# A change to a kernel

A Trainium2 kernel in raw Bass for eight cores. Each change is traced through the code before it is run; then its result is given, and at the end why.

## The inputs

From the reference program:

~~~python
D_MODEL = 1024
BATCH = 4
SEQ = 4096
DEPTH = 1
CONV_DIM = D_MODEL
CONV_GROUPS = 8
CONV_K = 3
MLSTM_HEADS = 4
MLSTM_DQK = 128
MLSTM_DV = 256
MLSTM_DIM = MLSTM_HEADS * MLSTM_DV
CHUNK = 128
D_FF = 2816
N_MOD = 6
EPS = 1e-6
IN_SIZES = (CONV_DIM, CONV_DIM, CONV_DIM,
            MLSTM_HEADS * MLSTM_DQK, MLSTM_HEADS * MLSTM_DQK,
            MLSTM_DIM, MLSTM_DIM, MLSTM_HEADS, MLSTM_HEADS,
            D_MODEL, D_MODEL)
N_IN = 3 * CONV_DIM + 2 * MLSTM_HEADS * MLSTM_DQK + 2 * MLSTM_DIM + 2 * MLSTM_HEADS + 2 * D_MODEL
F_GATE_OFFSET = 3 * CONV_DIM + 2 * MLSTM_HEADS * MLSTM_DQK + 2 * MLSTM_DIM + MLSTM_HEADS
kernel_name = "hybrid_conv_mlstm_adaln_block"
def setup_inputs(seed: int = 0) -> dict:
    key = jax.random.key(seed)
    ks = jax.random.split(key, 20)
    f32 = jnp.float32
    nrm = lambda k, shape, scale: jax.random.normal(k, shape, f32) * scale
    b_in = nrm(ks[6], (DEPTH, N_IN), 0.01)
    f_bias = jnp.linspace(3.0, 6.0, MLSTM_HEADS, dtype=f32)
    b_in = b_in.at[:, F_GATE_OFFSET:F_GATE_OFFSET + MLSTM_HEADS].add(f_bias)
    return {
        "x": nrm(ks[0], (BATCH, SEQ, D_MODEL), 1.0),
        "c": nrm(ks[1], (BATCH, D_MODEL), 1.0),
        "w_ada": nrm(ks[2], (DEPTH, D_MODEL, N_MOD * D_MODEL), 0.5 * D_MODEL ** -0.5),
        "b_ada": nrm(ks[3], (DEPTH, N_MOD * D_MODEL), 0.01),
        "g_norm_mix": 1.0 + nrm(ks[4], (DEPTH, D_MODEL), 0.05),
        "w_in": nrm(ks[5], (DEPTH, D_MODEL, N_IN), D_MODEL ** -0.5),
        "b_in": b_in,
        "conv_mix_w": nrm(ks[7], (DEPTH, CONV_K, CONV_DIM), CONV_K ** -0.5),
        "mlstm_head_g": 1.0 + nrm(ks[8], (DEPTH, MLSTM_HEADS, MLSTM_DV), 0.05),
        "w_proj_conv": nrm(ks[9], (DEPTH, CONV_DIM, D_MODEL), CONV_DIM ** -0.5),
        "w_proj_mlstm": nrm(ks[10], (DEPTH, MLSTM_DIM, D_MODEL), MLSTM_DIM ** -0.5),
        "w_out": nrm(ks[11], (DEPTH, D_MODEL, D_MODEL), D_MODEL ** -0.5),
        "g_norm_ffn": 1.0 + nrm(ks[12], (DEPTH, D_MODEL), 0.05),
        "w_up": nrm(ks[13], (DEPTH, D_MODEL, 2 * D_FF), D_MODEL ** -0.5),
        "conv_ffn_w": nrm(ks[14], (DEPTH, CONV_K, D_FF), CONV_K ** -0.5),
        "w_down": nrm(ks[15], (DEPTH, D_FF, D_MODEL), D_FF ** -0.5),
        "g_final": 1.0 + nrm(ks[16], (D_MODEL,), 0.05),
    }
~~~

## The kernel

This version passes the check below. Parts that the changes do not touch are left out, as marked.

~~~python
import numpy as np
import concourse.bass as bass
import concourse.mybir as mybir
from concourse.bass_utils import run_bass_kernel_spmd
from contextlib import ExitStack
F32 = mybir.dt.float32
BF16 = mybir.dt.bfloat16
AF = mybir.ActivationFunctionType
ALU = mybir.AluOpType
AX = mybir.AxisListType
D = 1024
DFF = 2816
# ... lines 13 to 17 left out
NPF = 16
# ... lines 19 to 29 left out
          [(C0 + i * 128, 128, 3072 + i * 128) for i in range(8)]]
TBS = [[(C0 - HAL, 512), (C0 - HAL + 512, 258), (C0 - HAL + 770, 258)], [(C0, 512), (C0 + 512, 512)]]
GROUPS = {"f": [[[0, 1, 2], [3, 4, 5], [6, 7, 8]], [[0, 1, 2, 3], [4, 5, 6, 7]]],
          "h2": [[[0, 1], [2, 3], [4, 5], [6, 7], [8]], [[0, 1], [2, 3], [4, 5], [6, 7]]]}
NCH = [9, 8]
T0S = [C0 - HAL, C0]
# ... lines 36 to 41 stand in the diff
    return next(g for g, cs in enumerate(GROUPS[kind][st]) if c in cs)
def chunks_in(st, t0, n):
    return [c for c, (a, p, _) in enumerate(CHUNKS[st]) if a < t0 + n and t0 < a + p]
def groups_in(kind, st, t0, n):
    return sorted({group_of(kind, st, c) for c in chunks_in(st, t0, n)})
def blocks_in(st, c):
# ... lines 48 to 53 left out
def mix_orders(st):
    nb, nch = len(TBS[st]), NCH[st]
    fill, at, t = [], {}, 0.0
# ... lines 57 to 63 left out
    for c in range(nch):
        unit("v", c)
        if c == 0:
            fill.append((t, ("G5", st)))
# ... lines 68 to 73 left out
    for j in range(8):
        if st == 0 and j in ADA_AT:
            fill.append((t, ("ada", ADA_AT[j])))
# ... lines 77 to 86 left out
    for c in range(nch):
        m = max(first + c * period, at["v", c, 1] + 3.0)
        late = max(m + 15.0, gates_done + 3.0 + 2.0 * c)
        mem += [(m, ("S", c)), (m + 1.0, ("K", c)), (m + 4.0, ("X", c, 0)), (m + 4.01, ("X", c, 1)), (m + 7.0, ("P", c, 0)), (m + 8.0, ("P", c, 1)),
                (late, ("D", c, 0)), (late + 1.0, ("D", c, 1))]
    pe = [x for _, x in sorted(fill + mem, key=lambda e: e[0])]
    us = {"S": 0.3, "K": 0.3, "X": 0.45, "P": 0.25, "D": 0.25, "v": 1.71, "G5": 0.1, "ada": 2.0}
# ... lines 94 to 97 left out
    act = [(when[x], ("ev",) + x) for x in pe if x[0] in ("o", "x", "gc", "X", "G5")]
    dve = [(when[x], ("ev",) + x) for x in pe if x[0] in ("v", "S", "K", "P", "D", "c", "b", "G5", "ada")]
# ... lines 100 to 109 left out
    order = lambda v: [x for _, x in sorted(v, key=lambda e: e[0])]
    return pe, order(act), order(dve)
MIX = [mix_orders(0), mix_orders(1)]
FSEQ_PE = [("G1", 2), ("G2", 2), ("G3", 2), ("G5", 2), ("M", 0), ("M", 1), ("k", 0, 0), ("k", 1, 0), ("gs", 0), ("k", 2, 0), ("k", 3, 0),
           ("k", 0, 1), ("k", 1, 1), ("k", 2, 1), ("k", 3, 1)]
# ... lines 115 to 121 stand in the diff
        [("G0", 1), ("q", 0), ("G1", 1), ("q", 1), ("G2", 1), ("q", 2), ("G3", 1), ("q", 3), ("G4", 1), ("k", 0), ("k", 1), ("k", 2), ("k", 3)]]
NGC = {0: 9, 1: 8, 2: NPF}
PASSES = [[(0, None), (1, 0), (2, 1), (3, 2), (4, 3)], [(5, 4), (6, 5), (7, 6), (0, 7)]]
OUT_PE = [[("out", 0), ("out", 1), ("out", 2), ("out", 3), ("tr", 0), ("out", 4), ("out", 5), ("tr", 1), ("out", 6), ("out", 7), ("tr", 2), ("out", 8)],
          [("out", 0), ("out", 1), ("out", 2), ("out", 3), ("tr", 0), ("out", 4), ("out", 5), ("tr", 1), ("out", 6), ("out", 7), ("tr", 2)]]
OUT_ACT = [[("sq", 0), ("sq", 1), ("sq", 2), ("sq", 3), ("tr", 0), ("sq", 4), ("sq", 5), ("tr", 1), ("sq", 6), ("sq", 7), ("tr", 2), ("sq", 8)],
           [("sq", 0), ("sq", 1), ("sq", 2), ("sq", 3), ("tr", 0), ("sq", 4), ("sq", 5), ("tr", 1), ("sq", 6), ("sq", 7), ("tr", 2)]]
OUT_DVE = [[("out", 0), ("xn", 0), ("out", 1), ("out", 2), ("xn", 1), ("out", 3), ("xn", 2), ("tr", 0), ("out", 4), ("xn", 3), ("out", 5), ("xn", 4),
            ("tr", 1), ("out", 6), ("xn", 5), ("out", 7), ("xn", 6), ("tr", 2), ("out", 8), ("xn", 7), ("xn", 8)],
           [("out", 0), ("out", 1), ("xn", 0), ("out", 2), ("xn", 1), ("out", 3), ("xn", 2), ("tr", 0), ("out", 4), ("xn", 3), ("out", 5), ("xn", 4),
            ("tr", 1), ("out", 6), ("xn", 5), ("out", 7), ("xn", 6), ("tr", 2), ("xn", 7)]]
# ... lines 133 to 137 left out
def weight_tiles():
    out = {}
    for n in (2, 3):
        out["ada", n] = ("w_ada", n * TW, 8, 512)
    out["k", 0] = ("w_in", IN_K, 8, 512)
    for n in (0, 1):
        out["ada", n] = ("w_ada", n * TW, 8, 512)
    for st in range(2):
# ... lines 146 to 152 left out
        for h in range(2):
            for nm, o in (("x", IN_X), ("c", IN_C), ("b", IN_B)):
                out[nm, st, h] = ("w_in", o + h * TW, 8, 512)
            if st == 0:
                for n in (4 + 2 * h, 5 + 2 * h):
                    out["ada", n] = ("w_ada", n * TW, 8, 512)
        for h in range(2):
            out["gc", st, h] = ("w_in", IN_GC + h * TW, 8, 512)
            out["pc", st, h] = ("w_proj_conv", h * TW, 8, 512)
            if st == 0 and h == 0:
                out["ada", 10] = ("w_ada", 10 * TW, 8, 512)
# ... lines 164 to 188 left out
    def up(self, fam, *key, n=1):
        self.total[fam] = self.total.get(fam, 0) + n
        self.value[(fam,) + key] = self.total[fam]
        return self.sem(fam), n
    def at(self, fam, *key):
        return self.sem(fam), (1 if self.known is None else self.known[(fam,) + key])
# ... lines 195 to 200 left out
class Banks:
    def __init__(self, known):
        self.known, self.at, self.held, self.n, self.kept = known, {}, {}, 0, set()
    def _own(self, b, name, freed):
        before = self.held.get(b)
# ... lines 206 to 212 left out
        self.at[name] = b
# ... lines 214 to 219 left out
        self.at[name] = b
# ... lines 221 to 223 left out
        self.at[name] = b
        return b, self._own(b, name, freed)
    def of(self, name):
        return 0 if self.known is None else self.known[name]
class Slots:
# ... lines 229 to 235 left out
    def free(self, key, *behind):
        self.order.append((key, behind))
# ... lines 238 to 243 left out
def build(known):
    nc = bass.Bass("TRN2", target_bir_lowering=False)
    K = Ctx()
    K.nc = nc
    dram = lambda name, shape, kind="ExternalInput": nc.dram_tensor(name, list(shape), F32, kind=kind).ap()
    K.dr = {n: dram(n, s) for n, s in (
        ("xin", [4096, D]), ("pcol", [128, NPC]), ("bada_row", [1, 2048]), ("b_row", [1, 1536]), ("g_final", [1, D]),
        ("w_gate", [128, 64]), ("w_ada", [128, 12 * TW]), ("w_in", [128, 16 * TW]), ("w_proj_conv", [128, 2 * TW]),
        ("w_proj_mlstm", [128, 2 * TW]), ("w_out", [128, 2 * TW]), ("w_up_a", [128, 8 * DFF]), ("w_up_g", [128, 8 * DFF]),
        ("w_down", [128, 2 * 22 * 512]))}
    K.dr["y"] = dram("y", [2048, D], kind="ExternalOutput")
    with ExitStack() as es:
        K.T = Tally(nc, es, known and known["sem"])
        K.P = Banks(known and known["bank"])
        K.S = Slots(known and known["slot"])
# ... lines 259 to 264 left out
    return nc, {"sem": K.T.value, "bank": K.P.at, "slot": K.S.order}
# ... lines 266 to 269 left out
    K.identb = sb("identb", [128, 128], BF16)
    K.identf = sb("identf", [128, 128])
    K.maskf = sb("maskf", [128, 128])
    K.onesf = sb("onesf", [128, 128])
    K.onesb = sb("onesb", [128, 128], BF16)
    K.pcol = sb("pcol_t", [128, NPC])
    K.modc = sb("modc", [128, 48])
    K.G1 = sb("G1", [128, 8])
    K.G2 = sb("G2", [128, 8])
    K.bqs = sb("bqs", [128, 4])
    K.scol = sb("scol", [128, 8], BF16)
    K.scolbc = sb("scolbc", [128, 8, 128], BF16)
    K.wgate = sb("wgate", [128, 8, 8], BF16)
    K.gt1bc = sb("gt1bc", [128, D], BF16)
    K.gt2bc = sb("gt2bc", [128, D], BF16)
    K.gfinbc = sb("gfinbc", [128, D])
    K.bvbc = sb("bvbc", [128, D], BF16)
    K.C32 = sb("C32", [128, 4, 257])
    K.Cb = sb("Cb", [128, 4, 257], BF16)
    K.mcarry = sb("mcarry", [1, 4])
    K.uhalo = sb("uhalo", [128, 8, 2])
    K.ahalo = sb("ahalo", [128, NFF, 2])
    K.wslot = [sb(f"wslot{i}", [128, 8, 512], BF16) for i in range(NSLOT)]
    K.xt = [sb(f"xt{i}", [128, D])[:] for i in range(2)]
    K.xnb = [sb(f"xnb{i}", [128, D], BF16) for i in range(4)]
    K.sqj = sb("sqj", [128, D], BF16)
    K.stat = sb("stat", [128, 3 * 72])
    K.sml = [sb(f"sml{i}", [128, 12]) for i in range(2)]
    K.gmt = {n: sb("gm_" + n, [128, 64]) for n in ("abs", "e", "logf", "alpha", "b", "tmp", "wG", "sold", "dmin", "wGp", "wGpr")}
    K.gmr = {n: sb("gr_" + n, [1, 72]) for n in ("arow", "grow", "mb", "mp", "sold")}
    K.acol = sb("gm_acol", [128, 1])
    K.graw = sb("graw", [128, 16, 8])
    K.graws = sb("graws", [128, 9, 8])
    K.grow8 = sb("grow8", [128, 8])
    K.psum = es.enter_context(nc.psum_tensor("psum", [128, 8, 512], F32))
# ... lines 305 to 310 left out
    def at(region, o, shape, dt=F32):
        n = 1
        for s_ in shape[1:]:
            n *= s_
        b0 = off[region] + o
        if dt == BF16:
            v = flat[0:shape[0], b0 // 4:b0 // 4 + n // 2].bitcast(BF16)
        else:
            v = flat[0:shape[0], b0 // 4:b0 // 4 + n]
        if len(shape) == 3:
            v = v.rearrange("p (a b) -> p a b", b=shape[2])
        elif len(shape) == 4:
            v = v.rearrange("p (a b c) -> p a b c", b=shape[2], c=shape[3])
        return v
    K.hT = at("A", 0, [128, 8, NTP], BF16)
    K.sgoT = at("B", 0, [128, 8, NTP], BF16)
    K.qT = at("C", 0, [128, 4, NTP], BF16)
    K.kT = at("C", 8320, [128, 4, NTP], BF16)
    K.zT = at("C", 0, [128, 8, NTP], BF16)
    K.ktok = at("D", 0, [128, 9, 512], BF16)
    K.vaug = at("D", 9216, [128, 9, 4, 257], BF16)
    K.ycT = at("E", 0, [128, 8, NTP], BF16)
    K.x1 = at("D", 0, [128, 8, D])
    K.xt = K.xt + [at("C", i * 4096, [128, D]) for i in range(4)] + [at("A", i * 4096, [128, D]) for i in range(3)]
    K.xs = at("F", 0, [128, NTP])
    K.u = at("F", 4160, [128, NTP + 2])
    K.t3 = at("F", 8336, [128, NTP])
    K.sgf = [at("F", 0, [128, NTP]), at("F", 8336, [128, NTP])]
    K.Sm = [at("F", 12512 + i * 1024, [128, 4, 128], BF16) for i in range(2)]
    K.Xs = at("F", 14560, [128, 4, 257])
    K.sg = [at("F", i * 2080, [128, NTP], BF16) for i in range(2)]
    K.zc = [at("F", 4160 + i * 4160, [128, NTP]) for i in range(2)]
    K.badabc = at("F", 18688, [128, 512])
    K.act = ([at("B", j * 2080, [128, NTP], BF16) for j in range(8)] + [at("C", j * 2080, [128, NTP], BF16) for j in range(8)]
             + [at("F", j * 2080, [128, NTP], BF16) for j in range(6)])
    K.as_ = [at("F", 12480 + i * 4168, [128, NTP + 2]) for i in range(2)]
    K.t3f = [at("E", 16640 - 8320 + i * 4160, [128, NTP]) for i in range(2)]
    K.xnp = [at("D", i * 2048, [128, D], BF16) for i in range(13)] + [at("E", i * 2048, [128, D], BF16) for i in range(3)]
    K.kwp = at("B", 0, [128, 16, 512], BF16)
    K.hTp = [at("F", i * 8192, [128, 8, 512], BF16) for i in range(2)]
    K.MT = at("F", 0, [128, 8, 512], BF16)
    K.nsb = at("F", 16384, [128, 512])
    K.shn = [at("F", 18432 + i * 2048, [128, 512]) for i in range(2)]
    K.bkbc = at("E", 3 * 2048, [128, 512], BF16)
    K.shbc = at("E", 3 * 2048 + 1024, [128, 8, 128], BF16)
    K.rmsb = at("F", 16384, [128, NPF, 128], BF16)
    K.xnb = [t[:] for t in K.xnb] + [at("F", 8192 + i * 2048, [128, D], BF16) for i in range(4)] + [at("E", 9216, [128, D], BF16)]
# ... lines 358 to 361 left out
    K.wv = wv
    K.row = lambda n, c, w=1: K.gmr[n][0:1, c * 4:(c + w) * 4]
    names = ([("p", c) for c in range(NPF)] + [("f", st, i) for st in range(2) for i in range(NCH[st])]
             + [("h2", st, c) for st in range(2) for c in range(NCH[st])] + [("y", st, c) for st in range(2) for c in range(8)])
    K.stat_of = {n: i * 3 for i, n in enumerate(names)}
# ... lines 367 to 369 left out
    K.xnb_of, K.xnb_before, held = {}, {}, {}
    for name, i in seq:
        K.xnb_of[name] = i
        K.xnb_before[name] = held.get(i)
        held[i] = name
    K.xt_of, K.xt_before, held = {}, {}, {0: ("f", 0, 3), 1: ("f", 0, 4)}
    for n, name in enumerate([("r", 0, 0)] + [("f", 1, c) for c in range(8)]):
        K.xt_of[name] = n % 2
        K.xt_before[name] = held.get(n % 2)
# ... lines 379 to 384 left out
    kind, st, c = name
# ... lines 386 to 390 left out
def pe_program(K):
    pe, T, P, S, psum = K.nc.tensor, K.T, K.P, K.S, K.psum
# ... lines 393 to 402 left out
    def ada_cols(n):
        w = weights(("ada", n))
        b, olds = P.take(("ada", n), "dve_out")
        freed(olds)
        for cb in range(4):
            for k in range(8):
                ins = pe.matmul(psum[:, b, cb:cb + 1], lhsT=w[:, k, cb * 128:(cb + 1) * 128], rhs=K.scol[:, k:k + 1], start=(k == 0), stop=(k == 7))
        ins.then_inc(*T.up("psum", "ada", n))
    def ada_bcast(n):
# ... lines 412 to 416 left out
        ins.then_inc(*T.up("psum", "ada", n))
    def ada(n):
# ... lines 419 to 446 left out
    def unit_h(kind, name, st, key, col0, freed_by, blocks=None):
# ... lines 448 to 452 left out
    def prefix_keys(c):
# ... lines 454 to 464 left out
        ins.then_inc(*T.up("psum", "kp", c))
# ... lines 466 to 470 left out
        ins.then_inc(*T.up("psum", "gp", c))
    def shift_rows():
        pe.wait_ge(*T.at("shbc", 1))
        for k in range(8):
            ins = pe.matmul(psum[:, 7, NPF * 8:NPF * 8 + 8], lhsT=K.shbc[:, k, :], rhs=K.wgate[:, k, :], start=(k == 0), stop=(k == 7))
        ins.then_inc(*T.up("psum", "row8"))
        w = weights(("k", 0))
        b, olds = P.take(("row",), "dve_out")
        freed(olds)
        for k in range(8):
            ins = pe.matmul(psum[:, b, :], lhsT=K.shbc[:, k, :], rhs=w[:, k, :], start=(k == 0), stop=(k == 7))
        ins.then_inc(*T.up("psum", "row"))
# ... lines 483 to 492 left out
    def gate_step(kind, st):
# ... lines 494 to 512 left out
        elif kind == "G5":
# ... lines 514 to 516 left out
            pe.matmul(psum[:, b4, 0:ng], lhsT=K.onesf[0:1, :], rhs=K.row("mp", 0, NGC[st]), start=True, stop=True).then_inc(*T.up("psum", "g4", st))
            if st < 2:
# ... lines 519 to 521 left out
                pe.matmul(psum[:, b5, 0:ng], lhsT=K.onesf[0:1, :], rhs=K.row("sold", 0, NGC[st]), start=True, stop=True).then_inc(*T.up("psum", "g5", st))
# ... lines 523 to 528 left out
        P.kept = set(took.values())
# ... lines 530 to 545 left out
        P.kept = set()
# ... lines 547 to 590 left out
    def mem_A(st, c):
# ... lines 592 to 597 left out
        ins.then_inc(*T.up("psum", "S", st, c))
# ... lines 599 to 694 left out
        for kind, c in OUT_PE[st]:
# ... lines 696 to 712 left out
    def up(st):
        nb = len(TBS[st])
        for kind, j, part in UPSEQ[st]:
            if kind == "tr":
                h2_group(st, j)
                continue
            blocks = (range(1), range(1, nb), range(nb))[part]
            key = ("u" + kind, st, j // 4)
            unit_h("h2", key[:1] + (st, j), st, key, (j % 4) * 128, "act_out" if kind == "a" else "dve_out", blocks)
            if part > 0 and (j % 4 == 3 or j == NFF - 1):
                S.free(key, "psum", *key[:1], st, j, nb - 1)
    def down(st):
        main = [c for c in range(NCH[st]) if CHUNKS[st][c][1] == 128]
        for i in range(2):
# ... lines 727 to 739 left out
            for s in range(3):
                S.free(("dn", st, i, s), "psum", "dn", st, i, main[-1])
    pe.wait_ge(*T.at("scol", 0))
    for n in (2, 3):
        ada_cols(n)
        S.free(("ada", n), "psum", "ada", n)
    P.keep(7, ("gp",), "dve_out")
# ... lines 747 to 750 left out
    for g, cs in enumerate(PGROUPS):
        for c in cs:
            if 0 < g < len(PGROUPS) - 1 and c in cs[-2:]:
                prefix_group(g + 1, cs[-2:].index(c))
            prefix_keys(c)
# ... lines 756 to 765 stand in the diff
            front(0, i)
        elif kind == "gs":
            stage_gates(0)
        elif kind == "M":
            prefix_state(PASSES[i], FRONT_M if i == 1 else {})
# ... lines 771 to 774 left out
    S.free(("k", 0), "psum", "k", 0, 3, 2)
    for st in range(2):
        if st == 1:
            stage_gates(1)
        for kind, i in KSEQ[st]:
            if kind in "qk":
                unit_h("f", (kind, st, i), st, (kind, st), i * 128, "act_out")
                if i == 3:
                    S.free((kind, st), "psum", kind, st, 3, len(TBS[st]) - 1)
# ... lines 784 to 792 left out
def act_program(K):
    act, T, P, psum, pcol, modc = K.nc.scalar, K.T, K.P, K.psum, K.pcol, K.modc
# ... lines 795 to 800 left out
    def transp(tag, dst, col0, n, G, sh0):
        two = tag[0] == "h2"
        for k in range(8):
# ... lines 804 to 806 left out
            b, c = P.of(("tr",) + tag + (last,)), 256 if two and k % 2 else 0
            act.activation(out=dst[:, k, col0:col0 + n], in_=psum[:, b, c:c + n], func=AF.Identity, bias=modc[:, sh0 + k:sh0 + k + 1],
                           scale=G[:, k:k + 1])._wait_ge(*T.at("psum", "tr", *tag, last)).then_inc(*T.up("act_out", "tr", *tag, k))
    def prefix_group(g):
        n = sum(XSEQ[c][1] for c in PGROUPS[g])
        if g >= 2:
            act.wait_ge(*T.at("psum", "gp", PGROUPS[g - 2][-1]))
        for k in (0, 3, 6):
            act.activation(out=K.hTp[g % 2][:, k, 0:n], in_=psum[:, P.of(("tr", "p", g, k)), 0:n], func=AF.Identity, scale=K.G1[:, k:k + 1])._wait_ge(
# ... lines 816 to 825 left out
    def evac(name, st, i, out, func, **kw):
        t0, n = TBS[st][i]
        act.activation(out=out[:, t0:t0 + n], in_=psum[:, P.of(name + (i,)), 0:n], func=func, **kw)._wait_ge(*T.at("psum", *name, i)).then_inc(*T.up("act_out", *name, i))
# ... lines 829 to 834 left out
    def gate_step(kind, st):
# ... lines 836 to 840 left out
        elif kind == "G1":
            act.activation(out=gr["grow"][:, 0:ng], in_=psum[0:1, P.of(("g1", st)), 0:ng], func=AF.Copy)._wait_ge(*T.at("psum", "g1", st)).then_inc(*T.up("act_out", "g1", st))
        elif kind == "G3":
            act.activation(out=gr["arow"][:, 0:ng], in_=psum[0:1, P.of(("g3", st)), 0:ng], func=AF.Copy)._wait_ge(*T.at("psum", "g3", st)).then_inc(*T.up("act_out", "g3", st))
        elif kind == "G4" and st < 2:
            act.activation(out=K.row("sold", 0, NGC[st]), in_=K.row("sold", 0, NGC[st]), func=AF.Exp)._wait_ge(*T.at("gate", "sold_in", st)).then_inc(*T.up("gate_act", "sold", st))
        elif kind == "G5":
# ... lines 848 to 850 left out
            act.activation(out=gm["sold"][:, 0:ng], in_=psum[:, P.of(("g5", st)), 0:ng], func=AF.Copy)._wait_ge(*T.at("psum", "g5", st)).then_inc(*T.up("act_out", "g5", st))
            act.activation(out=gm["wG"][:, 0:ng], in_=gm["tmp"][:, 0:ng], func=AF.Exp)._wait_ge(*T.at("gate", "tmp", st)).then_inc(*T.up("wG", st))
            act.activation(out=gm["dmin"][:, 0:ng], in_=gm["b"][:, 0:ng], func=AF.Exp, scale=-1.0)._wait_ge(*T.at("dve_out", "g4", st)).then_inc(*T.up("dmin", st))
    def prefix_state(accs):
        for _, fb in accs:
            if fb is None:
                act.activation(out=K.nsb, in_=psum[:, P.of(("Mn",)), :], func=AF.Copy)._wait_ge(*T.at("psum", "Mn")).then_inc(*T.up("act_out", "Mn"))
# ... lines 858 to 862 left out
    def need(*evs):
        for ev in evs:
            if T.new("act", ev):
                act.wait_ge(*ev)
# ... lines 867 to 965 left out
    def up(st):
        nb = len(TBS[st])
        for kind, j, part in UPSEQ[st]:
            if kind == "tr":
                h2_group(st, j)
            elif kind == "a":
                up_a(st, j, (range(1), range(1, nb), range(nb))[part])
# ... lines 973 to 989 left out
    for kind, i, *part in FSEQ_ACT:
# ... lines 991 to 993 left out
        elif kind == "f":
            if i == 0:
                act.wait_ge(*T.at("xn", "f", 0, 2))
# ... lines 997 to 999 left out
        elif kind == "k":
            if (i, part) == (0, [0]):
                act.wait_ge(*T.at("xn", "f", 0, 8))
# ... lines 1003 to 1020 left out
def dve_program(K):
# ... lines 1022 to 1029 left out
    def ada_cols(n):
        dve.tensor_tensor(out=modc[:, n * 4:n * 4 + 4], in0=psum[:, P.of(("ada", n)), 0:4], in1=pcol[:, PC_ADA + n * 4:PC_ADA + n * 4 + 4],
                          op=ALU.add)._wait_ge(*T.at("psum", "ada", n)).then_inc(*T.up("dve_out", "ada", n))
    def ada_bcast(n):
        dst, half = (K.gt1bc, n - 4) if n < 6 else (K.gt2bc, n - 10)
        dve.wait_ge(*T.at("bada", n))
        dve.tensor_tensor(out=dst[:, half * 512:(half + 1) * 512], in0=psum[:, P.of(("ada", n)), :], in1=K.badabc, op=ALU.add)._wait_ge(*T.at("psum", "ada", n)).then_inc(
            *T.up("dve_out", "ada", n))
    def need(*evs):
        for ev in evs:
            if T.new("dve", ev):
                dve.wait_ge(*ev)
    def ada(n):
        (ada_bcast if n in (4, 5, 10, 11) else ada_cols)(n)
    def gain(n, behind):
        dst, sc0, g0 = ((K.G1, 8, PC_GMIX), (K.G2, 32, PC_GFFN))[n - 1]
        dve.scalar_tensor_tensor(out=dst[:], in0=modc[:, sc0:sc0 + 8], scalar=1.0, in1=pcol[:, g0:g0 + 8], op0=ALU.add, op1=ALU.mult)._wait_ge(*T.at("dve_out", "ada", behind)).then_inc(
            *T.up("gain", n))
    def rstd(name, p):
        s = K.stat_of[name]
        dve.reciprocal(out=K.stat[0:p, s + 2:s + 3], in_=K.stat[0:p, s + 1:s + 2])._wait_ge(*T.at("sd", *name)).then_inc(*T.up("rs", *name))
        dve.wait_ge(*T.at("rs", *name))
        return K.stat[0:p, s + 2:s + 3]
    def norm(name, src, dst, p, behind=None):
        rs = rstd(name, p)
        if behind is not None:
            dve.wait_ge(*behind)
        dve.tensor_scalar(out=dst, in0=src, scalar1=rs, scalar2=None, op0=ALU.mult).then_inc(*T.up("xn", *name))
# ... lines 1058 to 1060 left out
    def transp(tag, dst, col0, n, G, sh0):
        two = tag[0] == "h2"
        for k in range(8):
# ... lines 1064 to 1066 left out
            b, c = P.of(("tr",) + tag + (last,)), 256 if two and k % 2 else 0
            dve.tensor_scalar(out=dst[:, k, col0:col0 + n], in0=psum[:, b, c:c + n], scalar1=G[:, k:k + 1], scalar2=modc[:, sh0 + k:sh0 + k + 1],
                              op0=ALU.mult, op1=ALU.add)._wait_ge(*T.at("psum", "tr", *tag, last)).then_inc(*T.up("dve_out", "tr", *tag, k))
    def prefix_group(g, half):
        n = sum(XSEQ[c][1] for c in PGROUPS[g])
        if g >= 2:
            need(T.at("psum", "gp", PGROUPS[g - 2][-1]))
        for k in ((1, 2), (4, 5, 7))[half]:
            dve.tensor_scalar(out=K.hTp[g % 2][:, k, 0:n], in0=psum[:, P.of(("tr", "p", g, k)), 0:n], scalar1=K.G1[:, k:k + 1], scalar2=None,
                              op0=ALU.mult)._wait_ge(*T.at("psum", "tr", "p", g, k)).then_inc(*T.up("dve_out", "tr", "p", g, k))
# ... lines 1077 to 1079 left out
    def front(st, g):
        c0, n = group_cols("f", st, g)
        transp(("f", st, g), K.hT, c0, n, K.G1, SH1)
    def h2_group(st, g):
        c0, n = group_cols("h2", st, g)
        transp(("h2", st, g), K.hT, c0, n, K.G2, SH2)
    def prefix_keys(c):
# ... lines 1087 to 1094 stand in the diff
    def shift_cols(h):
        dve.tensor_copy(out=K.shbc[:, 4 * h:4 * h + 4, :], in_=modc[:, SH1 + 4 * h:SH1 + 4 * h + 4].rearrange("p (k o) -> p k o", o=1).to_broadcast([128, 4, 128]))._wait_ge(
            *T.at("dve_out", "ada", h)).then_inc(*T.up("shbc", h))
    def prefix_gates():
        b = 0 if P.known is None else 7
        dve.tensor_tensor(out=K.grow8[:], in0=psum[:, b, NPF * 8:NPF * 8 + 8], in1=pcol[:, PC_BG:PC_BG + 8], op=ALU.add)._wait_ge(*T.at("psum", "row8")).then_inc(
            *T.up("grow8"))
        for c0, c1, p in ((0, NPF - 1, 128), (NPF - 1, NPF, PLAST)):
            ins = dve.tensor_tensor(out=K.graw[0:p, c0:c1, :], in0=psum[0:p, b, c0 * 8:c1 * 8].rearrange("p (c g) -> p c g", g=8),
                                    in1=rs_of(c0, c1, p).to_broadcast([p, c1 - c0, 8]), op=ALU.mult)
        ins.then_inc(*T.up("dve_out", "gp"))
        dve.wait_ge(*T.at("dve_out", "gp"))
        need(T.at("grow8"))
        for c0, c1, p in ((0, NPF - 1, 128), (NPF - 1, NPF, PLAST)):
            ins = dve.tensor_tensor(out=K.graw[0:p, c0:c1, :], in0=K.graw[0:p, c0:c1, :],
                                    in1=K.grow8[0:p, :].rearrange("p (o g) -> p o g", o=1).to_broadcast([p, c1 - c0, 8]), op=ALU.add)
        ins.then_inc(*T.up("graw"))
    def key_row():
        dve.wait_ge(*T.at("bk"))
        dve.tensor_tensor(out=K.bkbc, in0=psum[:, P.of(("row",)), :], in1=K.bkbc, op=ALU.add)._wait_ge(*T.at("psum", "row")).then_inc(*T.up("dve_out", "row"))
    def gate_evac(raw, b, c0, c1, p):
        return dve.tensor_tensor(out=raw[0:p, c0:c1, :], in0=psum[0:p, b, c0 * 8:c1 * 8].rearrange("p (c g) -> p c g", g=8),
                                 in1=pcol[0:p, PC_BG:PC_BG + 8].rearrange("p (o g) -> p o g", o=1).to_broadcast([p, c1 - c0, 8]), op=ALU.add)
    def stage_gates(st):
        b = P.of(("gs", st))
# ... lines 1120 to 1125 left out
    def gate_step(kind, st):
        nch = NGC[st]
        ng = nch * 4
        gm, gr, row = K.gmt, K.gmr, K.row
# ... lines 1130 to 1132 left out
        def chain(ins, *what):
            ins.then_inc(*T.up("row", *what, st))
            dve.wait_ge(*T.at("row", *what, st))
        if kind == "G0":
            dve.scalar_tensor_tensor(out=v("abs"), in0=fg, scalar=-1.0, in1=fg, op0=ALU.mult, op1=ALU.max)._wait_ge(*(T.at("graw") if st == 2 else T.at("dve_out", "gs", st))).then_inc(*T.up("gate", "abs", st))
            dve.scalar_tensor_tensor(out=v("logf"), in0=fg, scalar=0.0, in1=v("e"), op0=ALU.min, op1=ALU.subtract)._wait_ge(*T.at("gate_act", "ln", st)).then_inc(*T.up("gate", "logf", st))
        elif kind == "G1":
            b0 = P.of(("g0", st))
# ... lines 1141 to 1145 left out
        elif kind == "G2":
            dve.tensor_reduce(out=K.acol[0:ng, :], in_=psum[0:ng, P.of(("g2", st)), 0:128], axis=AX.X, op=ALU.max)._wait_ge(*T.at("psum", "g2", st)).then_inc(*T.up("gate", "g2", st))
        elif kind == "G4" and st == 2:
# ... lines 1149 to 1151 left out
            while d < nch:
                dve.tensor_copy(out=row(dst, nch - d, d), in_=row(src, nch - d, d))
                chain(dve.tensor_tensor(out=row(dst, 0, nch - d), in0=row(src, 0, nch - d), in1=row(src, d, nch - d), op=ALU.add), "s", d)
                src, dst, d = dst, src, d * 2
            chain(dve.tensor_copy(out=row("mp", 0, nch), in_=row("mb", 0, nch)), "s", nch)
            chain(dve.tensor_tensor(out=row("arow", 0, nch), in0=row("arow", 0, nch), in1=row("mp", 0, nch), op=ALU.add), "a")
            chain(dve.tensor_reduce(out=row("mb", 0), in_=gr["arow"][0:1, 0:ng].rearrange("p (c h) -> p h c", h=4), axis=AX.X, op=ALU.max), "b")
            chain(dve.tensor_tensor(out=K.mcarry[:], in0=row("mb", 0), in1=row("mp", 0), op=ALU.max), "m")
# ... lines 1160 to 1162 left out
        elif kind == "G4":
            dve.wait_ge(*T.at("act_out", "g3", st))
            chain(dve.tensor_copy(out=row("mb", 0), in_=K.mcarry[:]), "b", 0)
            for c in range(nch):
                chain(dve.tensor_tensor(out=row("mp", c), in0=row("mb", c), in1=row("arow", c), op=ALU.max), "m", c)
                chain(dve.tensor_tensor(out=row("mb", c + 1), in0=row("mp", c), in1=row("grow", c), op=ALU.add), "b", c + 1)
                if st == 0 and c == 0:
                    chain(dve.tensor_scalar(out=row("mb", 1), in0=row("mb", 1), scalar1=pcol[0:1, PC_FLAG:PC_FLAG + 1], scalar2=None, op0=ALU.mult), "f")
            dve.tensor_copy(out=K.mcarry[:], in_=row("mb", nch)).then_inc(*T.up("gate", "mp", st))
            if st == 1:
                dve.wait_ge(*T.at("psum", "g5", 0))
            dve.tensor_tensor(out=row("sold", 0, nch), in0=row("mb", 0, nch), in1=row("mp", 0, nch), op=ALU.subtract).then_inc(*T.up("gate", "sold_in", st))
            dve.wait_ge(*T.at("gate_act", "sold", st))
            if st == 0:
                dve.tensor_scalar(out=row("sold", 1), in0=row("sold", 1), scalar1=pcol[0:1, PC_FLAG:PC_FLAG + 1], scalar2=None, op0=ALU.mult).then_inc(
                    *T.up("sold_row", st))
            else:
                dve.tensor_copy(out=K.mcarry[:], in_=row("mb", nch)).then_inc(*T.up("sold_row", st))
        elif kind == "G5":
            b4 = P.of(("g4", st))
            ins = dve.tensor_tensor(out=gm["tmp"][:, 0:ng], in0=gm["alpha"][:, 0:ng], in1=psum[:, b4, 0:ng], op=(ALU.add if st == 2 else ALU.subtract))._wait_ge(*T.at("psum", "g4", st))
# ... lines 1184 to 1187 left out
            dve.tensor_tensor(out=gm["b"][:, 0:ng], in0=gm["b"][:, 0:ng], in1=psum[:, b4, 0:ng], op=ALU.add)._wait_ge(*T.at("dve_out", "g0", st)).then_inc(*T.up("dve_out", "g4", st))
    def key_weights():
        dve.wait_ge(*T.at("wGp"))
        for c0, c1, p in ((0, NPF - 1, 128), (NPF - 1, NPF, PLAST)):
            v = lambda n: K.gmt[n][0:p, c0 * 4:c1 * 4].rearrange("p (c h) -> p c h", h=4)
            ins = dve.tensor_tensor(out=v("wGpr"), in0=v("wGp"), in1=rs_of(c0, c1, p).to_broadcast([p, c1 - c0, 4]), op=ALU.mult)
        ins.then_inc(*T.up("wGpr"))
        dve.wait_ge(*T.at("wGpr"))
# ... lines 1196 to 1202 stand in the diff
                continue
            dve.wait_ge(*T.at("shn", fb))
            dve.scalar_tensor_tensor(out=K.MT[:, fb, :], in0=psum[:, P.of(("M", fb)), :], scalar=K.G1[:, fb:fb + 1], in1=K.shn[fb % 2],
                                     op0=ALU.mult, op1=ALU.add)._wait_ge(*T.at("psum", "M", fb)).then_inc(*T.up("dve_out", "M", fb))
    def ones_v(st):
# ... lines 1208 to 1214 left out
    def state():
        dve.tensor_copy(out=K.C32[:, :, 256:257], in_=psum[:, P.of(("sn",)), 0:4].rearrange("p (h o) -> p h o", o=1))._wait_ge(*T.at("psum", "sn")).then_inc(*T.up("dve_out", "sn"))
        dve.wait_ge(*T.at("dve_out", "sn"))
        for h in range(4):
            dve.scalar_tensor_tensor(out=K.C32[:, h, 0:256], in0=K.bvbc[:, h * 256:(h + 1) * 256], scalar=K.C32[:, h, 256:257], in1=psum[:, P.of(("sC", h)), 0:256],
                                     op0=ALU.mult, op1=ALU.add)._wait_ge(*T.at("psum", "sC", h)).then_inc(*T.up("dve_out", "sC", h))
    def values(st, c, half):
        p = CHUNKS[st][c][1]
        dve.tensor_tensor(out=K.vaug[0:p, c, 2 * half:2 * half + 2, 0:256], in0=heads(psum[0:p, P.of(("v", st, c, half)), :], 256),
                          in1=heads(K.bvbc[0:p, half * 512:(half + 1) * 512], 256), op=ALU.add)._wait_ge(
            *T.at("psum", "v", st, c, half)).then_inc(*T.up("dve_out", "v", st, c, half))
    def mem_K(st, c):
        p = CHUNKS[st][c][1]
        dve.tensor_tensor(out=heads(K.ktok[0:p, c, :], 128), in0=heads(psum[0:p, P.of(("K", st, c)), :], 128),
                          in1=over_heads(K.gmt["wG"][0:p, c * 4:c * 4 + 4], 128, p), op=ALU.mult)._wait_ge(*T.at("psum", "K", st, c)).then_inc(*T.up("dve_out", "K", st, c))
    def mem_S(st, c):
        p = CHUNKS[st][c][1]
        if c >= 2:
            need(T.at("psum", "X", st, c - 2, 1))
        need(T.at("psum", "S", st, c))
        for h in range(4):
            ins = dve.scalar_tensor_tensor(out=K.Sm[c % 2][0:p, h, 0:p], in0=psum[0:p, P.of(("S", st, c)), h * 128:h * 128 + p],
                                           scalar=K.gmt["wG"][0:p, c * 4 + h:c * 4 + h + 1], in1=K.maskf[0:p, 0:p], op0=ALU.mult, op1=ALU.mult)
        ins.then_inc(*T.up("dve_out", "S", st, c))
    def mem_P(st, c, pair):
        need(T.at("Cb", st, c))
        for h in (pair * 2, pair * 2 + 1):
            dve.scalar_tensor_tensor(out=K.C32[:, h, :], in0=K.C32[:, h, :], scalar=K.gmt["sold"][:, c * 4 + h:c * 4 + h + 1],
                                     in1=psum[:, P.of(("P", st, c, h)), 0:257], op0=ALU.mult, op1=ALU.add)._wait_ge(
                *T.at("psum", "P", st, c, h)).then_inc(*T.up("dve_out", "P", st, c, h))
    def mem_d4(st, c):
# ... lines 1246 to 1248 left out
        dve.scalar_tensor_tensor(out=d4.rearrange("p (h o) -> p h o", o=1), in0=den, scalar=-1.0, in1=den, op0=ALU.mult, op1=ALU.max)._wait_ge(
# ... lines 1250 to 1252 left out
    def mem_f4(st, c):
# ... lines 1254 to 1257 left out
        dve.tensor_tensor(out=f4, in0=f4, in1=d4, op=ALU.mult)._wait_ge(*T.at("f4a", st, c)).then_inc(*T.up("f4", st, c))
    def mem_D(st, c, half):
# ... lines 1260 to 1262 left out
        dve.tensor_tensor(out=sgo, in0=psum[:, P.of(("D", st, c, half)), :].rearrange("p (k t) -> p k t", k=4)[:, :, 0:p], in1=sgo, op=ALU.mult)._wait_ge(
            *T.at("psum", "D", st, c, half)).then_inc(*T.up("dve_out", "D", st, c, half))
    def mix(st):
        nb, t0_ = len(TBS[st]), T0S[st]
        for kind, *a in MIX[st][2]:
# ... lines 1268 to 1271 left out
            elif kind == "sgo":
                j, = a
                dve.tensor_scalar(out=K.sgoT[:, j, t0_:NT], in0=K.sgf[j % 2][:, t0_:NT], scalar1=col(PC_GH + j), scalar2=None, op0=ALU.mult)._wait_ge(
# ... lines 1275 to 1281 left out
            elif kind == "u_out":
                j, = a
                if st == 0:
                    dve.tensor_scalar(out=K.u[:, 2 + t0_:2 + t0_ + HAL], in0=K.u[:, 2 + t0_:2 + t0_ + HAL], scalar1=flag, scalar2=None, op0=ALU.mult)._wait_ge(
                        *T.at("dve_out", "c", st, j, 0)).then_inc(*T.up("u_flag", j))
                dve.tensor_copy(out=K.uhalo[:, j, :], in_=K.u[:, NT:NT + 2])._wait_ge(*T.at("dve_out", "c", st, j, nb - 1)).then_inc(*T.up("uh", st, j))
            elif kind == "taps":
# ... lines 1289 to 1291 left out
                dve.scalar_tensor_tensor(out=K.t3[:, t0_:NT], in0=K.u[:, 1 + t0_:NT + 1], scalar=col(cw + 1), in1=K.t3[:, t0_:NT], op0=ALU.mult, op1=ALU.add)._wait_ge(
                    *T.at("tap2", st, j)).then_inc(*T.up("tap1", st, j))
                dve.scalar_tensor_tensor(out=K.t3[:, t0_:NT], in0=K.u[:, t0_:NT], scalar=col(cw), in1=K.t3[:, t0_:NT], op0=ALU.mult, op1=ALU.add)._wait_ge(
# ... lines 1295 to 1310 left out
            elif a[0] == "c":
# ... lines 1312 to 1314 left out
                dve.scalar_tensor_tensor(out=K.u[:, 2 + t0:2 + t0 + n], in0=psum[:, P.of(("c", st, j, i)), 0:n], scalar=col(PC_B + 16 + j),
                                         in1=K.xs[:, t0:t0 + n], op0=ALU.add, op1=ALU.mult)._wait_ge(*T.at("psum", "c", st, j, i)).then_inc(
                    *T.up("dve_out", "c", st, j, i))
            elif a[0] == "b":
# ... lines 1319 to 1321 left out
                dve.scalar_tensor_tensor(out=K.ycT[:, j, t0:t0 + n], in0=psum[:, P.of(("b", st, j, i)), 0:n], scalar=col(PC_B + 8 + j),
                                         in1=K.t3[:, t0:t0 + n], op0=ALU.add, op1=ALU.mult)._wait_ge(*T.at("psum", "b", st, j, i)).then_inc(
                    *T.up("dve_out", "b", st, j, i))
    def gate_out(st, i):
# ... lines 1326 to 1328 left out
        dve.tensor_tensor(out=w, in0=w, in1=K.gt1bc[:, i * 512:(i + 1) * 512].rearrange("p (o n) -> p o n", o=1).to_broadcast([128, 8, 512]),
                          op=ALU.mult)._wait_ge(*T.at(f"w{K.S.place[key]}", *key)).then_inc(*T.up("gated", *key))
    def gate_down(st, i, s):
# ... lines 1332 to 1334 left out
        dve.tensor_tensor(out=w, in0=w, in1=K.gt2bc[:, i * 512:(i + 1) * 512].rearrange("p (o n) -> p o n", o=1).to_broadcast([128, KS[s][1], 512]),
                          op=ALU.mult)._wait_ge(*T.at(f"w{K.S.place[key]}", *key)).then_inc(*T.up("gated", *key))
    def merge(st):
        for j in range(8):
            sg, zc = K.sg[j % 2], K.zc[j % 2]
            for i, (t0, n) in enumerate(TBS[st]):
                dve.wait_ge(*T.at("act_out", "gc", st, j, i))
                dve.tensor_tensor(out=zc[:, t0:t0 + n], in0=psum[:, P.of(("pc", st, j, i)), 0:n], in1=sg[:, t0:t0 + n], op=ALU.mult)._wait_ge(*T.at("psum", "pc", st, j, i)).then_inc(
# ... lines 1343 to 1345 left out
            for i, (t0, n) in enumerate(TBS[st]):
                dve.wait_ge(*T.at("act_out", "gm", st, j, i))
                dve.tensor_tensor(out=sg[:, t0:t0 + n], in0=psum[:, P.of(("pm", st, j, i)), 0:n], in1=sg[:, t0:t0 + n], op=ALU.mult)._wait_ge(*T.at("psum", "pm", st, j, i)).then_inc(
                    *T.up("dve_out", "pm", st, j, i))
                dve.tensor_tensor(out=K.zT[:, j, t0:t0 + n], in0=sg[:, t0:t0 + n], in1=zc[:, t0:t0 + n], op=ALU.add)._wait_ge(*T.at("dve_out", "pm", st, j, i)).then_inc(*T.up("z", st, j, i))
# ... lines 1351 to 1358 left out
    def out_proj(st):
        for kind, c in OUT_DVE[st]:
# ... lines 1361 to 1367 left out
            for i in range(2):
                need(T.at(f"r{c}", st, c))
                v = dst[:, i * 512:(i + 1) * 512]
                dve.tensor_tensor(out=v, in0=psum[0:CHUNKS[st][c][1], P.of(("out", st, c, i)), :], in1=v, op=ALU.add)._wait_ge(
                    *T.at("psum", "out", st, c, i)).then_inc(*T.up("dve_out", "out", st, c, i))
    def up_a(st, j, blocks):
# ... lines 1374 to 1381 left out
        if st == 0 and blocks[0] == 0:
            dve.tensor_scalar(out=a_s[:, 2 + t0_:2 + t0_ + HAL], in0=a_s[:, 2 + t0_:2 + t0_ + HAL], scalar1=flag, scalar2=None, op0=ALU.mult).then_inc(
# ... lines 1384 to 1387 left out
        dve.scalar_tensor_tensor(out=t3[:, e0:e1], in0=a_s[:, 1 + e0:1 + e1], scalar=col(cw + 1), in1=t3[:, e0:e1], op0=ALU.mult, op1=ALU.add)._wait_ge(*T.at("tapf2", st, j, blocks[-1])).then_inc(
            *T.up("tapf1", st, j, blocks[-1]))
        dve.scalar_tensor_tensor(out=t3[:, e0:e1], in0=a_s[:, e0:e1], scalar=col(cw), in1=t3[:, e0:e1], op0=ALU.mult, op1=ALU.add)._wait_ge(*T.at("tapf1", st, j, blocks[-1])).then_inc(
            *T.up("taps_f", st, j, blocks[-1]))
    def up_g(st, j, blocks):
        nb = len(TBS[st])
        t3 = K.t3f[j % 2]
        for i in blocks:
            t0, n = TBS[st][i]
            need(T.at("silu", st, j, 0 if j < 2 and i == 0 else nb - 1))
            dve.tensor_tensor(out=K.act[j][:, t0:t0 + n], in0=psum[:, P.of(("ug", st, j, i)), 0:n], in1=t3[:, t0:t0 + n], op=ALU.mult)._wait_ge(
                *T.at("psum", "ug", st, j, i)).then_inc(*T.up("dve_out", "ug", st, j, i))
    def up(st):
        nb = len(TBS[st])
        for kind, j, part in UPSEQ[st]:
            if kind == "tr":
                h2_group(st, j)
                continue
            blocks = (range(1), range(1, nb), range(nb))[part]
            if kind == "a":
                up_a(st, j, blocks)
            else:
                up_g(st, j, blocks)
                if j in GATE_AT:
                    gate_down(st, 0, GATE_AT[j])
    def down(st):
        main = [c for c in range(NCH[st]) if CHUNKS[st][c][1] == 128]
        for i in range(2):
            for n, c in enumerate(main):
                ci = c - (1 - st)
                xv = K.x1[:, ci, :]
                dve.tensor_tensor(out=xv[:, i * 512:(i + 1) * 512], in0=psum[:, P.of(("dn", st, i, c)), :], in1=xv[:, i * 512:(i + 1) * 512], op=ALU.add)._wait_ge(*T.at("psum", "dn", st, i, c)).then_inc(
                    *T.up("dve_out", "dn", st, i, c))
                if i == 1:
                    name = ("y", st, ci)
                    rs = rstd(name, 128)
                    if st == 0 and ci == 0:
                        dve.wait_ge(*T.at("gfin"))
                    dve.scalar_tensor_tensor(out=xv, in0=xv, scalar=rs, in1=K.gfinbc[:], op0=ALU.mult, op1=ALU.mult).then_inc(*T.up("y", st, ci))
# ... lines 1427 to 1442 left out
    dve.tensor_scalar(out=K.bqs[:], in0=pcol[:, PC_B + 24:PC_B + 28], scalar1=QS, scalar2=None, op0=ALU.mult)._wait_ge(*T.at("pcol")).then_inc(*T.up("bqs"))
    dve.tensor_copy(out=K.scolbc[:], in_=K.scol[:].rearrange("p (k o) -> p k o", o=1).to_broadcast([128, 8, 128]))._wait_ge(*T.at("scol", 0)).then_inc(*T.up("scolbc"))
    for n in (2, 3):
        ada_cols(n)
    gain(1, 3)
    dve.wait_ge(*T.at("gain", 1))
    for c in PGROUPS[0]:
        rstd(("p", c), XSEQ[c][1])
    prefix_group(0, 0)
    prefix_group(0, 1)
    for g, cs in enumerate(PGROUPS):
        for c in cs:
            if 0 < g < len(PGROUPS) - 1 and c in cs[-2:]:
                prefix_group(g + 1, cs[-2:].index(c))
            prefix_keys(c)
        if g == 0:
            prefix_group(1, 0)
            prefix_group(1, 1)
# ... lines 1461 to 1469 stand in the diff
            norm_xnb(("f", 0, i), K.xt[XF[i]][0:CHUNKS[0][i][1], :], CHUNKS[0][i][1])
        elif kind == "f":
# ... lines 1472 to 1479 stand in the diff
            weigh_keys(i)
        elif kind == "M":
            prefix_state(PASSES[i])
        else:
            gate_step(kind, i)
# ... lines 1485 to 1505 left out
def pool_program(K):
    pool, T, S, dr = K.nc.gpsimd, K.T, K.S, K.dr
    def weights(n):
        key = WORDER[n]
        name, t, kc, ncol = WT[key]
        i = S.place[key]
        if S.before(n) is not None:
            pool.wait_ge(*T.at(*S.before(n)))
        pool.dma_start(out=K.wslot[i][:].rearrange("p k n -> p (k n)")[:, 0:kc * ncol], in_=dr[name][:, t:t + kc * ncol], max_dma_last_dim=8192).then_inc(
            *T.up(f"w{i}", *key, n=16))
    def prefix_x(c):
        row0, p = XSEQ[c]
        pool.dma_start(out=K.xnp[c][0:p, :], in_=dr["xin"][row0:row0 + p, :]).then_inc(*T.up(f"xp{c}", n=16))
# ... lines 1519 to 1521 left out
    prefix_x(0)
    prefix_x(1)
    weights(2)
    pool.wait_ge(*T.at("pool0", "i"))
    pool.affine_select(out=K.identf[:], in_=K.identf[:], pattern=[[-1, 128]], compare_op=ALU.is_equal, fill=0.0, base=0, channel_multiplier=1).then_inc(
        *T.up("identf"))
    pool.memset(K.maskf[:], 1.0).then_inc(*T.up("pool0", "m"))
    pool.wait_ge(*T.at("pool0", "m"))
# ... lines 1530 to 1554 stand in the diff
    sp, T, dr = K.nc.sync, K.T, K.dr
    def load_residual(st, c):
        _, p, row0 = CHUNKS[st][c]
        ci = c - (1 - st)
        if ci < 0:
            sp.wait_ge(*T.at("xn", "f", 0, 3))
# ... lines 1561 to 1568 left out
    def load_front(c):
# ... lines 1570 to 1572 left out
        sp.wait_ge(*(T.at("xn", "h2", 0, 0) if before[0] == "r" else T.at("xn", *before)))
        sp.dma_start(out=K.xt[i][0:p, :], in_=dr["xin"][row0:row0 + p, :]).then_inc(*T.up(f"x{i}", "f", 1, c, n=16))
    def bada(n, before):
# ... lines 1576 to 1578 left out
        else:
            sp.wait_ge(*T.at("dve_out", "ada", before))
# ... lines 1581 to 1586 left out
    sp.wait_ge(*T.at("xn", "f", 0, 8))
# ... lines 1588 to 1665 left out
~~~

## The check

Each version is built for the chip and then run in the instruction-level simulator with its race detector on. The run must end, and the outputs must be finite and agree with the reference within bounds. A version can fail by a data race, a semaphore race, a deadlock, NaN or inf, wrong values, a read of memory that it has not written, or a refusal by the build. The simulator fills memory that was never written with NaN and refuses most reads of bytes that still belong to an earlier tile.

## Change 1, to the kernel above

~~~diff
--- before.py
+++ after.py
@@ -36,6 +36,7 @@
 NT = C0 + 1024
 XSEQ = [(c * 128, PLAST if c == NPF - 1 else 128) for c in range(NPF)] + [(2048 - HAL, HAL)] + [(2048 + i * 128, 128) for i in range(8)]
 PGROUPS = [[0, 1], [2, 3, 4, 5], [6, 7, 8, 9], [10, 11, 12, 13], [14, 15]]
+NROW = 10
 PGROUP_OF = {c: g for g, cs in enumerate(PGROUPS) for c in cs}
 XF = [6, 7, 8, 0, 1, 2, 3, 4, 5]
 def group_of(kind, st, c):
@@ -115,7 +116,7 @@
 FRONT_M = {2: (0, 0), 4: (0, 1), 6: (1, 0), 8: (1, 1), 10: (2, 0), 12: (2, 1)}
 FSEQ_ACT = [("xn", 0), ("xn", 1), ("G0", 2), ("xn", 2), ("G1", 2), ("xn", 3), ("G3", 2), ("xn", 4), ("xn", 5), ("G5", 2), ("xn", 6), ("xn", 7), ("xn", 8),
             ("M", 0), ("f", 0), ("f", 1), ("f", 2), ("M", 1), ("k", 0, 0), ("k", 1, 0), ("k", 2, 0), ("k", 3, 0), ("k", 0, 1), ("k", 1, 1), ("k", 2, 1), ("k", 3, 1)]
-FSEQ_DVE = ([("G0", 2), ("G1", 2), ("xn", 0), ("G2", 2), ("row", 0), ("xn", 1), ("G4", 2), ("G5", 2)] + [("kw", c) for c in range(4)]
+FSEQ_DVE = ([("G0", 2), ("G1", 2), ("xn", 0), ("G2", 2), ("xn", 1), ("G4", 2), ("G5", 2)] + [("kw", c) for c in range(4)]
             + [e for c in range(4, NPF) for e in ([("kw", c)] + ([("xn", c // 2)] if c % 2 == 0 else []))]
             + [("xn", 8), ("M", 0), ("f", 0), ("f", 1), ("f", 2), ("M", 1), ("gs", 0)])
 KSEQ = [[("G0", 0), ("q", 0), ("G1", 0), ("q", 1), ("G2", 0), ("q", 2), ("G3", 0), ("q", 3), ("G4", 0), ("state", 0)],
@@ -756,10 +757,11 @@
         if g == 0:
             prefix_group(1, 0)
             prefix_group(1, 1)
-    for n in (0, 1):
-        ada_cols(n)
-        S.free(("ada", n), "psum", "ada", n)
-    shift_rows()
+        if g == 2:
+            for n in (0, 1):
+                ada_cols(n)
+                S.free(("ada", n), "psum", "ada", n)
+            shift_rows()
     P.kept = set()
     for kind, i, *part in FSEQ_PE:
         if kind == "f":
@@ -1087,8 +1089,13 @@
         p = XSEQ[c][1]
         rs = K.stat[0:p, K.stat_of["p", c] + 2:K.stat_of["p", c] + 3]
         need(T.at("rs", "p", c))
-        dve.tensor_scalar(out=K.kwp[0:p, c, :], in0=psum[0:p, P.of(("kp", c)), :], scalar1=rs, scalar2=None, op0=ALU.mult)._wait_ge(
-            *T.at("psum", "kp", c)).then_inc(*T.up("dve_out", "kp", c))
+        if c < NROW:
+            dve.tensor_scalar(out=K.kwp[0:p, c, :], in0=psum[0:p, P.of(("kp", c)), :], scalar1=rs, scalar2=None, op0=ALU.mult)._wait_ge(
+                *T.at("psum", "kp", c)).then_inc(*T.up("dve_out", "kp", c))
+        else:
+            need(T.at("dve_out", "row"))
+            dve.scalar_tensor_tensor(out=K.kwp[0:p, c, :], in0=psum[0:p, P.of(("kp", c)), :], scalar=rs, in1=K.bkbc[0:p, :], op0=ALU.mult, op1=ALU.add)._wait_ge(
+                *T.at("psum", "kp", c)).then_inc(*T.up("dve_out", "kp", c))
     def rs_of(c0, c1, p):
         a = K.stat_of["p", 0]
         return K.stat[0:p, a + c0 * 3:a + c1 * 3].rearrange("p (c s) -> p c s", s=3)[:, :, 2:3]
@@ -1196,7 +1203,7 @@
     def weigh_keys(c):
         p = XSEQ[c][1]
         dve.tensor_tensor(out=heads(K.kwp[0:p, c, :], 128), in0=heads(K.kwp[0:p, c, :], 128), in1=over_heads(K.gmt["wGpr"][0:p, c * 4:c * 4 + 4], 128, p),
-                          op=ALU.mult)._wait_ge(*T.at("row_add", c)).then_inc(*T.up("kwg", c))
+                          op=ALU.mult)._wait_ge(*(T.at("row_add", c) if c < NROW else T.at("dve_out", "kp", c))).then_inc(*T.up("kwg", c))
     def prefix_state(accs):
         for _, fb in accs:
             if fb is None:
@@ -1461,9 +1468,11 @@
         if g + 1 < len(PGROUPS):
             for c in PGROUPS[g + 1]:
                 rstd(("p", c), XSEQ[c][1])
-    for n in (0, 1):
-        ada_cols(n)
-        shift_cols(n)
+        if g == 2:
+            for n in (0, 1):
+                ada_cols(n)
+                shift_cols(n)
+            key_row()
     prefix_gates()
     for kind, i in FSEQ_DVE:
         if kind == "xn":
@@ -1472,8 +1481,6 @@
             front(0, i)
         elif kind == "gs":
             stage_gates(0)
-        elif kind == "row":
-            key_row()
         elif kind == "kw":
             if i == 0:
                 key_weights()
@@ -1530,25 +1537,27 @@
     pool.affine_select(out=K.maskf[:], in_=K.maskf[:], pattern=[[1, 128]], compare_op=ALU.is_ge, fill=0.0, base=0, channel_multiplier=-1).then_inc(
         *T.up("maskf"))
     pool.dma_start(out=K.wgate[:].rearrange("p k n -> p (k n)"), in_=dr["w_gate"]).then_inc(*T.up("wgate", n=16))
-    for c in range(2, NPF):
+    for c in range(2, 10):
         prefix_x(c)
     weights(3)
     weights(4)
+    for c in range(10, NPF):
+        prefix_x(c)
     pool.dma_start(out=K.bkbc, in_=dr["b_row"][:, 0:512].partition_broadcast(128)).then_inc(*T.up("bk", n=16))
     for i, (_, p, row0) in enumerate(CHUNKS[0]):
         pool.dma_start(out=K.xt[XF[i]][0:p, :], in_=dr["xin"][row0:row0 + p, :]).then_inc(*T.up(f"xf{i}", n=16))
     for n in (5, 6, 7):
         weights(n)
     pool.dma_start(out=K.bvbc[:], in_=dr["b_row"][:, 512:1536].partition_broadcast(128)).then_inc(*T.up("bv", n=16))
+    pool.wait_ge(*T.at("dve_out", "row"))
+    for c in range(NROW):
+        p = XSEQ[c][1]
+        pool.tensor_tensor(out=K.kwp[0:p, c, :], in0=K.kwp[0:p, c, :], in1=K.bkbc[0:p, :], op=ALU.add).then_inc(*T.up("row_add", c))
     pool.wait_ge(*T.at("sd", "p", NPF - 1))
     for c in range(NPF):
         p, a = XSEQ[c][1], K.stat_of["p", c] + 1
         ins = pool.tensor_scalar(out=K.rmsb[0:p, c, :], in0=K.onesf[0:p, :], scalar1=K.stat[0:p, a:a + 1], scalar2=None, op0=ALU.mult)
     ins.then_inc(*T.up("rmsb"))
-    pool.wait_ge(*T.at("dve_out", "row"))
-    for c in range(NPF):
-        p = XSEQ[c][1]
-        pool.tensor_tensor(out=K.kwp[0:p, c, :], in0=K.kwp[0:p, c, :], in1=K.bkbc[0:p, :], op=ALU.add).then_inc(*T.up("row_add", c))
     for n in range(8, len(WORDER)):
         weights(n)
 def sp_program(K):
~~~

### Trace

1. The hunks, in order.
 - `NROW = 10`: a new constant.
 - `FSEQ_DVE`: loses `("row", 0)`.
 - PE main loop: `ada_cols(0)`, `ada_cols(1)` and `shift_rows()` move from after the `PGROUPS` loop to the end of its trip g == 2. Touches weight slots, bank 7 columns 128 to 135, a bank for `("row",)`, and `psum` increments.
 - DVE `prefix_keys`: for c >= 10 it adds `K.bkbc` while evacuating.
 - `weigh_keys`: for c >= 10 it waits on `dve_out` kp instead of `row_add`.
 - DVE main loop: `ada_cols`, `shift_cols` and `key_row` move to g == 2; `prefix_gates()` stays after the loop.
 - DVE dispatch: the `"row"` arm is removed.
 - Pool: `prefix_x(10..15)` goes behind `weights(3)` and `weights(4)`; the adds run for c < 10 only and go before the `rmsb` block.

2. `NROW` against the groups. `PGROUPS` is [0,1], [2..5], [6..9], [10..13], [14,15]. After trip g == 2, chunks 0 to 9 are done, ten of them. 10 matches `range(NROW)` and `c < NROW`.

3. DVE order around the row. Trip 0 evacuates kp 0 and 1, trip 1 kp 2 to 5, trip 2 kp 6 to 9, and then `key_row` increments `dve_out` for `row`. Pool's `pool.wait_ge(*T.at("dve_out", "row"))` is a count that includes the kp 0 to 9 increments. Pool therefore reads `kwp[0..9]` and `bkbc` after they land. The first Pool add is c = 0, a middle one c = 5, the last c = 9, each incrementing `row_add`. The DVE side waits `T.at("row_add", c) if c < NROW`. Chunks 0 to 9 close.

4. Chunks 10 to 15. `need(T.at("dve_out", "row"))` comes before the first read of the updated `bkbc`, so the same-engine read-after-write has its wait. The operands are PSUM `in0`, a [P,1] pointer scalar in SBUF and SBUF `in1`. That is one PSUM tensor, and the Trainium skill's PSUM page allows a VectorE instruction at most one PSUM tensor input. The value kp*rs + row equals what the evacuation and the Pool add gave before. `weigh_keys(10)` waits `dve_out` kp 10, and likewise up to 15. Legal and ordered.

5. Is `bkbc` overwritten or read early? `bkbc` is E bytes 6144 to 7168, `shbc` is 7168 to 9216, `xnp` ends in E at 6144, and the last `xnb` begins at 9216. They are disjoint. The DMA increments `bk`, and `key_row` begins with `dve.wait_ge(*T.at("bk"))`. The Pool queue issues it after `prefix_x(15)`, before any wait on `row`. Closed.

6. Can the g == 2 placement deadlock? PE finishes kp 9 and gp 9, then `ada_cols(0)` needs slot data for `("ada", 0)`, which is `weights(3)`, issued by Pool ahead of `prefix_x(10)`. DVE reads psum ada 0, runs `shift_cols(0)`, then the same for 1. PE waits in `shift_rows` on `T.at("shbc", 1)`, and the PE work that this depends on is already issued. DVE's `rstd` for chunks 10 to 13 precedes `ada_cols` and waits on ACT's `sd`. ACT's lines there are left out, but the `rstd` position is unchanged and its x loads (`prefix_x(10..13)`) wait on no row result. DVE evacuates its share of `prefix_group(3, ·)` before kp 8 and kp 9, so the banks PE may take are released by earlier DVE or ACT work. The bodies of `Banks.take` and `S.before` are left out. No cycle appears in the printed lines.

7. Bank 7 on the PE side. `P.keep(7, ("gp",), "dve_out")` reserves it, and `P.kept = set()` still comes after the loop. `shift_rows` writes `psum[:, 7, NPF * 8:NPF * 8 + 8]` with `start=(k == 0)`. The Trainium skill says a first matmul clears the written-bits of the whole bank × quadrants but not the data. PE matmuls run in program order, each increment sits on the last matmul of its block, and `row8` lies between chunk 9 and chunk 10, so no gate accumulation should be open. The chunk 0 to 9 data stay. No loss there.

8. Bank 7 on the DVE side: which wait covers gp 10 to 15? `prefix_gates` contains one PSUM wait:
 `..._wait_ge(*T.at("psum", "row8"))`
 and then reads `psum[0:p, b, c0 * 8:c1 * 8]` for c 0 to 14 and for c = 15, with b = 7. Before the change `shift_rows()` came after the loop, so the `row8` count on `psum` included gp 15. Now the `psum` order is … kp 9, gp 9, ada 0, ada 1, row8, row, … kp 10, gp 10, …, kp 15, gp 15. `row8` is reached six chunks before the last gate matmul.

9. Does another DVE wait cover gp 15? After `key_row`, trip 3 runs `prefix_group(4, 0)` and `(4, 1)`, whose `need(T.at("psum", "gp", PGROUPS[g - 2][-1]))` with g = 4 is gp 9. `prefix_keys(10..13)` waits `psum` kp up to 13. Trip 4 has kp 14 and kp 15, with no further group and no `rstd`. In PE's `prefix_keys` text, `T.up("psum", "kp", c)` stands ahead of `T.up("psum", "gp", c)`, with lines 466 to 470 between them left out. The wait for kp 15 therefore covers gp 14 but not gp 15. The `grow8` and `dve_out` gp waits are DVE's own increments. Nothing printed orders PE's chunk 15 gate matmuls against the reads in `prefix_gates`.

10. What is hit? For c0 = 15 the read is columns 120 to 127, exactly what gp 15 writes on the PLAST partitions. The first two reads (columns 128 to 135, then 0 to 119) also touch bank 7 in quadrants PE may still be writing, and the Trainium skill says two engines on one bank × quadrant collide even at disjoint columns. In time, DVE must first evacuate kp 15 over 512 columns while PE runs short gate matmuls, so values may well come out right. That is timing, not an order: no semaphore connects the two, and a race detector looks for that connection.

11. Remaining places. `rmsb` now follows the adds on Pool and keeps its own wait on `sd` p 15; its bytes, F 16384 to 20480, lie past `hTp`, which ends at 16384. `G5` and `key_weights` keep their waits, and nothing reads `row_add` for c >= 10. `S.free` for ada 0 and 1 moves with its matmuls. The removed `"row"` arm leaves no entry in `FSEQ_DVE` that falls through to `gate_step`.

12. Weighing. The Pool and DVE split of the row addition is ordered, and the early row has its data. The one fault is that moving `shift_rows` took away the cover `row8` gave to gp 10 to 15. kp 15 replaces all of that cover except gp 15. Certain on every schedule is the missing order; stale or wrong values are only possible. The forecast is a data race in PSUM bank 7 between the chunk 15 gate matmuls and `prefix_gates`. What could upset it is a wait inside the omitted PE lines, which seems unlikely to help, since the missing wait would have to be on DVE.

Verdict before the run: it fails with a data race (chance of passing: 6 in 100).

### Result

The version failed with a data race.

~~~text
PsumBankConflict: PSUM bank conflict (core 0): DVE READ(psum) and the earlier PE WRITE(psum) both use PSUM bank 7, partitions 0-31, and nothing orders them: the earlier instruction is PE instruction #528 and engine DVE is only synchronized with PE instructions through #520.
Prior Instruction I-652 :  PE Matmult out=[dt.float32@psum_set+3704:[[4096, 124], [1, 8]]] in=[dt.bfloat16@wgate_set+56:[[64, 128], [1, 8]], dt.bfloat16@arena_set+50864:[[58416, 128], [1, 124]]] start_tensor_calc=False stop_tensor_calc=True tile_size=(128, 128) tile_position=(0, 0)  update:S[s_psum]++1
Current Instruction I-10292 : DVE TensorTensor wait:S[s_psum]>=57 out=[dt.float32@grow8_set:[[8, 128], [1, 8]]] in=[dt.float32@psum_set+3712:[[4096, 128], [1, 8]], dt.float32@pcol_t_set+218:[[235, 128], [1, 8]]] op=AluOpType.add  update:S[s_grow8]++1
~~~

## Trying a fix

Steps 8 to 10 found this. The wait for 57 on `s_psum` is `row8`; PE #528 is chunk 15's last gate matmul (3704 = bank 7, column 120), beyond #520. The bank's first DVE read must wait for `gp` of `NPF - 1`, a later count that includes `row8`.

~~~diff
--- before.py
+++ after.py
@@ -1105,5 +1105,5 @@
     def prefix_gates():
         b = 0 if P.known is None else 7
-        dve.tensor_tensor(out=K.grow8[:], in0=psum[:, b, NPF * 8:NPF * 8 + 8], in1=pcol[:, PC_BG:PC_BG + 8], op=ALU.add)._wait_ge(*T.at("psum", "row8")).then_inc(
+        dve.tensor_tensor(out=K.grow8[:], in0=psum[:, b, NPF * 8:NPF * 8 + 8], in1=pcol[:, PC_BG:PC_BG + 8], op=ALU.add)._wait_ge(*T.at("psum", "gp", NPF - 1)).then_inc(
             *T.up("grow8"))
         for c0, c1, p in ((0, NPF - 1, 128), (NPF - 1, NPF, PLAST)):
~~~

PE raises the count for `gp` 15 on its last gate matmul, after all gate columns and `row8`, so all three reads of bank 7 in `prefix_gates` are ordered. The signal needs nothing that DVE does later, so no deadlock is added. Counts stay the same. The remaining risk is a second conflict in left-out ACT, PE or SP lines that leaned on the old order of `row8`, the row or the Pool adds; that seems moderate to small. Chance of passing: 86 in 100.

The patched version passed the check.

The pass confirms that the wait for `gp` of `NPF - 1` orders all three bank 7 reads in `prefix_gates`, and that no second fault lay behind it in the simulator; the patched version was not run on a chip. It cures the fault, adds no more order than the bank needs, and keeps the early row and both halves of the row addition. The printed lines show no other place to mend.

## Why change 1 failed

The deciding rule is in the message and the Trainium skill's PSUM page: two engines on one bank and quadrant must be ordered, even at disjoint columns. Before the change, `row8` came after gp 15 on PE, so the one wait covered both. By that page a collision raises an error and colliding reads mostly return wrong data. Whether the timing on a chip would let the two accesses meet was not tried.

The trace in hindsight. Steps 8 and 9 decided it: the `row8` wait loses chunks 10 to 15, and the kp 15 wait covers gp 14 but not gp 15. Step 10 foresaw the bank conflict at disjoint columns; the first pair reported is the `grow8` read. Step 4 is too strong where it says that the value equals the old one: `kwp` is `BF16`, so the old path rounded once at the evacuation and again at the Pool add, while the new one rounds only after the add. The two agree except for that rounding, and it had no part in the failure.

Steps 6, 7 and 9 rested partly on left-out lines: ACT's `sd`, `Banks.take`, and PE's gate matmuls. The result settles the step 9 doubt about an unseen covering wait, since the detector names a gp 15 matmul as unordered. The patched version, which keeps the early row, also settles the deadlock doubt of step 6 for the simulator.

To carry over. When a block whose semaphore increment sits last in an engine's order is moved earlier, list every instruction that waits on it and check whether that wait also covered other work of the engine that now comes after the block. Each such access that conflicts with what follows the wait, for example in PSUM by bank and quadrant or in SBUF by bytes, must be ordered in some other way, such as by a later wait that is already there or a new one: here the kp 15 wait already covered gp 10 to 14, and only gp 15 was left.
